# Hybrid SSD, top-k attention and pooling layer with a feed-forward network

A Trainium2 kernel in Tile, and a series of changes to it. Each change is traced through the code, then its result is given.

The kernel runs one layer over 512 tokens of 1,024 features: a norm, an input projection, SSD, top-128 attention and causal pooling branches, gated merging, an output projection, a feed-forward network and a final norm. Projection operands are split into a float32r part by `ACT.copy` or a scaled `ACT.activation` and a remainder by a subtraction, and `product` sums three matmuls per k-block in one PSUM bank. Branch work is written as generators held in `Stream` objects, which `tick()` steps between projection matmuls; the TensorE queue keeps the traced order under `manual_schedule`, and the waits between engines follow from tracked reads and writes of tiles. In the SSD branch `dt_prep` stores transposed cumulative decays in `acsT`, rounded values in rows 0 to 31 and remainders in rows 32 to 47. `sel` adds row h to row 32+h, so the `seg` matmul spreads one head's decays over the partitions, and the `ebc` matmul those of two heads over 64 partitions each.

## The inputs

The reference program's inputs, by name, type and shape:

~~~text
x: float32 [1, 512, 1024]
norm1_w: float32 [1, 1024]
w_in: float32 [1, 1024, 7252]
conv_w: float32 [1, 4, 1536]
conv_b: float32 [1, 1536]
dt_bias: float32 [1, 16]
a_log: float32 [1, 16]
d_skip: float32 [1, 16]
ssd_norm_w: float32 [1, 1024]
pool_w: float32 [1, 4, 128, 128]
pool_scale: float32 [1, 512]
w_up_ssd: float32 [1, 1024, 1024]
w_up_attn: float32 [1, 512, 1024]
w_up_pool: float32 [1, 512, 1024]
w_out: float32 [1, 1024, 1024]
norm2_w: float32 [1, 1024]
w_ffn_in: float32 [1, 1024, 5632]
w_ffn_out: float32 [1, 2816, 1024]
final_norm_w: float32 [1024]
~~~

## The kernel

This version passes the check below.

~~~python
from contextlib import ExitStack
import concourse.bass as bass
import concourse.tile as tile
from concourse import mybir
from concourse._compat import with_exitstack
from concourse.masks import make_identity
F32 = mybir.dt.float32
R32 = mybir.dt.float32r
AF = mybir.ActivationFunctionType
OP = mybir.AluOpType
P = 128
T = 512
D = 1024
NT = T // P
KD = D // P
EPS = 1e-6
RD = D ** -0.5
Z0, XBC0, DT0, Q0, K0, V0, QI0, KI0, U0, G0 = 0, 1024, 2560, 2576, 3088, 3216, 3344, 3600, 3668, 4180
FH = 2816
NH = FH // P
TOPK = 128
NEG = -3.0e38
BIG = float(2 ** 100)
LEAD = 3.0
LAG = 0.3
NLAG = 5.5
DEPTH = 1
SKEW = 2
SHARE = 0
ORDER = ("gate2", "xbc", "z")
RAW = 0.08
SLOTS = {"xn": 4, "yA": 2, "yP": 8, "A": 12, "T1": 4, "T2": 8, "th": 3, "xbc": 12, "m": 8}
class _Clock:
    def __init__(self):
        self.pe = 0.0
        self.end = 0.0
        self.chain = False
        self.busy = {}
    def take(self, eng, cost):
        if eng == "PE":
            self.pe += cost
            return
        at = max(self.busy.get(eng, 0.0), self.pe, self.end if self.chain else 0.0) + cost
        self.busy[eng] = at
        if self.chain:
            self.end = at
def _free(ap):
    n = 1
    for d in ap.shape[1:]:
        n *= d
    return n
class _Engine:
    def __init__(self, name, eng, clock):
        self.name, self.eng, self.clock = name, eng, clock
    def __getattr__(self, op):
        fn = getattr(self.eng, op)
        name, clock = self.name, self.clock
        def call(*args, **kw):
            aps = [a for a in list(args) + list(kw.values()) if hasattr(a, "shape") and hasattr(a, "dtype")]
            n = max(_free(a) for a in aps)
            if name == "PE":
                if op == "transpose":
                    c = 0.109
                else:
                    rhs = kw["rhs"]
                    n = _free(rhs)
                    c = max(n / 2400.0, 0.107) if rhs.dtype == R32 else 2 * max(n / 1200.0, 0.107)
            elif name == "DVE":
                c = (n + 65) / 960.0 + (RAW if clock.chain else 0.0)
            elif name == "ACT":
                c = 0.1 + n / 1090.0
            else:
                c = 0.1 + n * 0.00217
            clock.take(name, c)
            return fn(*args, **kw)
        return call
@with_exitstack
def kernel_body(
    ctx: ExitStack,
    tc: tile.TileContext,
    x: bass.AP,
    norm1_w: bass.AP,
    w_in: bass.AP,
    conv_w: bass.AP,
    conv_b: bass.AP,
    dt_bias: bass.AP,
    a_log: bass.AP,
    d_skip: bass.AP,
    ssd_norm_w: bass.AP,
    pool_w: bass.AP,
    pool_scale: bass.AP,
    w_up_ssd: bass.AP,
    w_up_attn: bass.AP,
    w_up_pool: bass.AP,
    w_out: bass.AP,
    norm2_w: bass.AP,
    w_ffn_in: bass.AP,
    w_ffn_out: bass.AP,
    final_norm_w: bass.AP,
    out: bass.AP,
):
    nc = tc.nc
    clk = _Clock()
    PE, ACT = _Engine("PE", nc.tensor, clk), _Engine("ACT", nc.scalar, clk)
    DVE, POOL = _Engine("DVE", nc.vector, clk), _Engine("POOL", nc.gpsimd, clk)
    SP, AQ = nc.sync, nc.scalar
    cpool = ctx.enter_context(tc.tile_pool(name="consts", bufs=1))
    wpool = ctx.enter_context(tc.tile_pool(name="weights", bufs=3))
    spool = ctx.enter_context(tc.tile_pool(name="slots", bufs=1))
    tiny = ctx.enter_context(tc.tile_pool(name="tiny", bufs=2))
    psum = ctx.enter_context(tc.tile_pool(name="psum", bufs=4, space=bass.MemoryType.PSUM))
    ctx.enter_context(tc.manual_schedule(engines={mybir.EngineType.PE}))
    streams = []
    class Stream:
        def __init__(self, gens, width, urgent=False):
            self.gens, self.width, self.live, self.urgent = list(gens), width, [], urgent
            streams.append(self)
        def refill(self):
            while self.gens and len(self.live) < self.width:
                self.live.append([self.gens.pop(0), 0.0])
        def step(self, force=False):
            self.refill()
            order = sorted(self.live, key=lambda e: e[1]) if force else self.live
            for ent in order:
                if ent[1] <= clk.pe or force:
                    clk.pe = max(clk.pe, ent[1])
                    clk.chain, clk.end = True, clk.pe
                    mark = clk.pe
                    try:
                        got = next(ent[0])
                    except StopIteration:
                        self.live.remove(ent)
                        self.refill()
                        got = None
                    clk.chain = False
                    if got == "wait":
                        ent[1] = clk.pe + 0.2
                        continue
                    ent[1] = clk.pe if got == "now" else max(clk.end, clk.pe) + LAG
                    return True
            return False
        def done(self):
            return not self.gens and not self.live
    def tick():
        behind = clk.busy.get("DVE", 0.0) - clk.pe > LEAD
        for st in list(streams):
            if st.done():
                streams.remove(st)
            elif (st.urgent or not behind) and st.step():
                return
    def need(st):
        while not st.done():
            if not st.step(force=True):
                clk.pe += 0.2
        if st in streams:
            streams.remove(st)
    uid = [0]
    def nm(s):
        uid[0] += 1
        return f"{s}_{uid[0]}"
    def const(shape, name, dtype=F32):
        return cpool.tile(shape, dtype, name=name, tag=name)
    def slot(tag, name, dtype=F32, shape=(P, T)):
        return spool.tile(list(shape), dtype, name=nm(name), tag=tag, bufs=SLOTS[tag])
    def small(shape, name, bufs=2, dtype=F32):
        return tiny.tile(list(shape), dtype, name=nm(name), tag=name, bufs=bufs)
    def pmm(name="mm"):
        return psum.tile([P, T], F32, name=nm(name), tag="mm")
    def paux(name="aux"):
        return psum.tile([P, T], F32, name=nm(name), tag="aux")
    def row_bcast(ap, n):
        return bass.AP(tensor=ap.tensor, offset=ap.offset, ap=[[0, P], [1, n]])
    def tsl(t):
        return slice(t * P, (t + 1) * P)
    def load_cols(parts, nk):
        raw = wpool.tile([P, 2048], F32, name=nm("raw"), tag="raw", bufs=2)
        width = 2048 // nk
        rv = raw.rearrange("p (k n) -> p k n", k=nk)
        o = 0
        for ap, c0, n in parts:
            SP.dma_start(rv[:, :, o:o + n], ap[:, c0:c0 + n].rearrange("(k p) n -> p k n", p=P))
            o += n
        assert o <= width
        return rv
    turn, share = [0], [0]
    def split_w(src, shape, eng=None):
        h = wpool.tile([P, D], R32, name=nm("wh"), tag="wh")
        l = wpool.tile([P, D], R32, name=nm("wl"), tag="wl")
        if len(shape) == 3:
            n = shape[1] * shape[2]
            h = h[:, :n].rearrange("p (k n) -> p k n", k=shape[1])
            l = l[:, :n].rearrange("p (k n) -> p k n", k=shape[1])
        if eng is None:
            turn[0] += 1
            eng = POOL if share[0] and turn[0] % share[0] == 0 else DVE
        ACT.copy(h, src)
        eng.tensor_tensor(l, src, h, op=OP.subtract)
        return h, l
    def split(src, h, l):
        ACT.copy(h, src)
        DVE.tensor_tensor(l, src, h, op=OP.subtract)
    def product(ps, wh, wl, xh, xl, nk, c=slice(0, T)):
        for k in range(nk):
            a, b = (wh(k), wl(k)) if callable(wh) else (wh[:, k, :], wl[:, k, :])
            PE.matmul(ps[:, c], lhsT=a, rhs=xh(k)[:, c], start=(k == 0), stop=False)
            PE.matmul(ps[:, c], lhsT=a, rhs=xl(k)[:, c], start=False, stop=False)
            PE.matmul(ps[:, c], lhsT=b, rhs=xh(k)[:, c], start=False, stop=(k == nk - 1))
            tick()
    halves = (slice(0, T // 2), slice(T // 2, T))
    win = w_in[0]
    xf = x[0]
    ones = const([P, P], "ones")
    POOL.memset(ones, 1.0)
    n1r = wpool.tile([1, D], F32, name="n1r", tag="wl")
    SP.dma_start(n1r, norm1_w[0:1, :])
    warm = const([P, 1], "warm")
    ACT.activation(warm, ones[:, 0:1], AF.Sqrt)
    xb = [slot("yA", "xb", shape=(P, 2, D)) for _ in range(2)]
    def load_x(t):
        SP.dma_start(xb[t // 2][:, t % 2, :], xf[tsl(t), :])
    load_x(0)
    load_x(1)
    raw0 = wpool.tile([P, KD, 256], F32, name=nm("raw"), tag="raw", bufs=2)
    def load_part(dst, c0, n):
        SP.dma_start(dst, win[:, c0:c0 + n].rearrange("(k p) n -> p k n", p=P))
    load_part(raw0[:, :, 0:P], QI0, P)
    load_x(2)
    load_part(raw0[:, :, P:2 * P], QI0 + P, P)
    load_x(3)
    raw1 = load_cols([(win, KI0, 112), (win, DT0, 16), (win, K0, 128)], KD)
    ident = const([P, P], "ident")
    make_identity(nc, ident)
    stats = [None]
    def rstd_of(st):
        ms = small([P, 1], "ms")
        DVE.scalar_tensor_tensor(ms, st[:, 0:1], EPS, st[:, 1:2], OP.add, OP.add)
        stats[0] = DVE.reciprocal(ms, ms).ins
        rs = small([P, 1], "rs")
        ACT.activation(rs, ms, AF.Sqrt)
        return rs
    def to_feature_major(src, hs, ls, t, get):
        for g in range(2):
            ps = get("tr")
            for i in range(4):
                PE.transpose(ps[:, tsl(i)], src(4 * g + i), ident)
            pv = ps.rearrange("p (k t) -> p k t", k=4)
            split(pv, hs[g][:, :, tsl(t)], ls[g][:, :, tsl(t)])
            yield "now"
    xnh = [slot("xn", "xnh", R32, (P, 4, T)) for _ in range(2)]
    xnl = [slot("xn", "xnl", R32, (P, 4, T)) for _ in range(2)]
    n1p = [pmm("n1p"), pmm("n1p")]
    for hf in range(2):
        PE.matmul(n1p[hf], lhsT=ones[0:1, :], rhs=n1r[:, hf * T:hf * T + T], start=True, stop=True)
    def norm1(t):
        xt = xb[t // 2][:, t % 2, :]
        st = small([P, 2], "st2")
        for hf in range(2):
            sq = slot("th", "sqj")
            ACT.activation(sq, xt[:, hf * T:hf * T + T], AF.Square, scale=RD, accum_out=st[:, hf:hf + 1])
        rs = rstd_of(st)
        for hf in range(2):
            xs = xt[:, hf * T:hf * T + T]
            DVE.scalar_tensor_tensor(xs, xs, rs, n1p[hf], OP.mult, OP.mult)
        yield
        yield from to_feature_major(lambda k: xt[:, k * P:(k + 1) * P], xnh, xnl, t, paux)
    need(Stream([norm1(0), norm1(1)], 2))
    norm_rest = Stream([norm1(2), norm1(3)], 2)
    def xh(k):
        return xnh[k // 4][:, k % 4, :]
    def xl(k):
        return xnl[k // 4][:, k % 4, :]
    ratio = const([P, 4, 16], "ratio")
    POOL.iota(ratio, pattern=[[0, 4], [1, 16]], base=1, channel_multiplier=0, allow_small_or_imprecise_dtypes=True)
    negc = const([P, P], "negc")
    POOL.memset(negc, 0.0)
    POOL.affine_select(negc, negc, pattern=[[-1, P]], compare_op=OP.is_ge, fill=NEG, base=0, channel_multiplier=1)
    triu = const([P, P], "triu")
    POOL.memset(triu, 1.0)
    POOL.affine_select(triu, triu, pattern=[[1, P]], compare_op=OP.is_ge, fill=0.0, base=0, channel_multiplier=-1)
    def c_dskip(f):
        return vcol[:, f:f + 1]
    def c_conv(i, f):
        return vcol[:, 8 + i * 12 + f:9 + i * 12 + f]
    def c_convb(f):
        return vcol[:, 56 + f:57 + f]
    def c_ssd(f):
        return vcol[:, 68 + f:69 + f]
    def c_pool(f):
        return vcol[:, 76 + f:77 + f]
    pending = []
    def flush(keep=0):
        while len(pending) > keep:
            w, body = pending.pop(0)
            body(w)
    def job(splitter, body):
        pending.append((splitter(), body))
        flush(DEPTH)
    def proj_job(src, evac):
        def body(w):
            ps = pmm()
            product(ps, *w, xh, xl, KD)
            evac(ps)
        job(lambda: split_w(src, (P, KD, P)), body)
    def stack(src, tag, name):
        outs = []
        for a in range(2):
            o = slot(tag, name, R32)
            hi, lo = slice(a * 64, a * 64 + 64), slice(64 - a * 64, 128 - a * 64)
            ACT.copy(o[hi, :], src[hi, :])
            DVE.tensor_tensor(o[lo, :], src[hi, :], o[hi, :], op=OP.subtract)
            outs.append(o)
        return outs
    def double(src, a, tag, name):
        h = slot(tag, name, R32)
        l = slot(tag, name, R32)
        hi, lo = slice(a * 64, a * 64 + 64), slice(64 - a * 64, 128 - a * 64)
        ACT.copy(h[hi, :], src[hi, :])
        ACT.copy(h[lo, :], src[hi, :])
        DVE.tensor_tensor(l[hi, :], src[hi, :], h[hi, :], op=OP.subtract)
        ACT.copy(l[lo, :], l[hi, :])
        return h, l
    def dot64(ps, qs, b, kk, w):
        PE.matmul(ps[:, :w], lhsT=qs[:, tsl(b)], rhs=kk[0][:, :w], start=True, stop=False)
        PE.matmul(ps[:, :w], lhsT=qs[:, tsl(b)], rhs=kk[1][:, :w], start=False, stop=True)
    first = [split_w(r, (P, KD, P), e) for r, e in ((raw0[:, :, tsl(0)], POOL), (raw0[:, :, tsl(1)], POOL), (raw1[:, :, tsl(0)], DVE))]
    share[0] = SHARE
    fps = [pmm() for _ in range(3)]
    for c in halves:
        for (wh, wl), ps in zip(first, fps):
            product(ps, wh, wl, xh, xl, KD, c)
        need(norm_rest)
    dsk = const([8, 2], "dsk")
    SP.dma_start(dsk, d_skip[0].rearrange("(a b) -> a b", b=2))
    vrow = slot("T1", "vrow", shape=(80, P))
    DVE.tensor_copy(vrow[0:8, :].rearrange("a (b c) -> a b c", b=2), dsk[:, :, None].to_broadcast([8, 2, 64]))
    SP.dma_start(vrow[8:56, :], conv_w[0].rearrange("i (f p) -> (i f) p", p=P))
    SP.dma_start(vrow[56:68, :], conv_b[0].rearrange("(f p) -> f p", p=P))
    SP.dma_start(vrow[68:76, :], ssd_norm_w[0].rearrange("(f p) -> f p", p=P))
    SP.dma_start(vrow[76:80, :], pool_scale[0].rearrange("(f p) -> f p", p=P))
    dtb = const([P, 16], "dtb")
    SP.dma_start(dtb, row_bcast(dt_bias, 16))
    expA = const([P, 16], "expA")
    SP.dma_start(expA, row_bcast(a_log, 16))
    sel = const([48, 16], "sel", R32)
    DVE.tensor_tensor(sel, ident[0:48, 0:16], ident[0:48, 32:48], op=OP.add)
    DVE.reciprocal(ratio, ratio)
    for g in range(4):
        DVE.tensor_scalar(ratio[:, g, :], ratio[:, g, :], float(2 << g), None, OP.mult)
    vps = paux("vps")
    PE.transpose(vps[:, 0:80], vrow, ident[0:80, 0:80])
    vcol = const([P, 80], "vcol")
    DVE.tensor_copy(vcol, vps[:, 0:80])
    DVE.tensor_scalar(vcol[:, 8:76], vcol[:, 8:76], 0.5, None, OP.mult)
    qi = stack(fps[0], "yP", "qi") + stack(fps[1], "yP", "qi")
    kd = slot("T1", "kd")
    ACT.copy(kd, fps[2])
    ki = double(fps[2], 0, "yP", "ki")
    wis = const([P, NT, 4], "wis")
    dt = const([P, NT, 16], "dt")
    def kd_tokens():
        yield
        ps = paux("kdt")
        for t in range(NT):
            PE.transpose(ps[:, tsl(t)], kd[:, tsl(t)], ident)
        pv = ps.rearrange("p (t f) -> p t f", t=NT)
        DVE.tensor_scalar(wis, pv[:, :, 64:68], 0.0625, None, OP.mult)
        DVE.tensor_tensor(dt, pv[:, :, 112:128], dtb[:, None, :].to_broadcast([P, NT, 16]), op=OP.add)
        yield
    def scores(b, sc):
        w = (b + 1) * P
        for h in range(4):
            ps = paux("score")
            dot64(ps, qi[h], b, ki, w)
            if h == 0:
                DVE.tensor_scalar(sc[:, :w], ps[:, :w], 0.0, wis[:, b, 0:1], OP.max, OP.mult)
            else:
                r = slot("T1", "relu")
                ACT.activation(r[:, :w], ps[:, :w], AF.Relu)
                DVE.scalar_tensor_tensor(sc[:, :w], r[:, :w], wis[:, b, h:h + 1], sc[:, :w], OP.mult, OP.add)
            yield
        DVE.tensor_tensor(sc[:, b * P:w], sc[:, b * P:w], negc, op=OP.add)
        yield
    def topk(b, sc):
        w = (b + 1) * P
        wk = slot("T1", "work")
        top = small([P, TOPK], "top", 1)
        cur = sc
        for i in range(TOPK // 8):
            DVE.max(out=top[:, i * 8:i * 8 + 8], in_=cur[:, :w])
            if i < TOPK // 8 - 1:
                DVE.match_replace(out=wk[:, :w], in_to_replace=top[:, i * 8:i * 8 + 8], in_values=cur[:, :w], imm_value=NEG)
                cur = wk
            yield
        thr = top[:, TOPK - 1:TOPK]
        need = small([P, 1], "need")
        DVE.tensor_scalar(wk[:, :TOPK], top, thr, 0.0, OP.is_equal, OP.add, accum_out=need)
        DVE.tensor_scalar(need, need, BIG, None, OP.mult)
        DVE.tensor_scalar(wk[:, :w], sc[:, :w], thr, BIG, OP.is_equal, OP.mult)
        DVE.tensor_scalar(sc[:, :w], sc[:, :w], thr, BIG, OP.is_gt, OP.mult)
        pre = slot("T1", "pre")
        DVE.tensor_tensor_scan(out=pre[:, :w], data0=wk[:, :w], data1=wk[:, :w], initial=0.0, op0=OP.add, op1=OP.bypass)
        DVE.scalar_tensor_tensor(wk[:, :w], pre[:, :w], need, wk[:, :w], OP.is_le, OP.mult)
        DVE.scalar_tensor_tensor(sc[:, :w], wk[:, :w], -BIG, sc[:, :w], OP.add, OP.add)
        picked.add(b)
        yield
    def dt_prep():
        n = NT * 16
        dv = dt.rearrange("p c h -> p (c h)")
        tc.keep_in_program_order(ACT.activation(expA, expA, AF.Exp))
        ab = small([P, n], "sp0", 1)
        DVE.scalar_tensor_tensor(ab, dv, -1.0, dv, OP.mult, OP.max)
        e = small([P, n], "sp1", 1)
        ACT.activation(e, ab, AF.Exp, scale=-1.0)
        den = ab
        DVE.tensor_scalar(den, e, 2.0, None, OP.add)
        DVE.reciprocal(den, den)
        s = e
        DVE.tensor_tensor(s, e, den, op=OP.mult)
        z = den
        DVE.tensor_tensor(z, s, s, op=OP.mult)
        q = small([P, n], "sp2", 1)
        DVE.tensor_scalar(q, z, 1.0 / 15.0, None, OP.mult)
        for c in (13.0, 11.0, 9.0, 7.0, 5.0, 3.0):
            DVE.scalar_tensor_tensor(q, q, 1.0 / c, z, OP.add, OP.mult)
        DVE.scalar_tensor_tensor(q, q, 1.0, s, OP.add, OP.mult)
        DVE.tensor_scalar(dv, dv, 0.0, None, OP.max)
        DVE.scalar_tensor_tensor(dv, q, 2.0, dv, OP.mult, OP.add)
        a = small([P, NT, 16], "sa", 1)
        DVE.scalar_tensor_tensor(a, dt, -1.0, expA[:, None, :].to_broadcast([P, NT, 16]), OP.mult, OP.mult)
        a3 = small([P, NT, 3, 16], "a3", 1)
        DVE.tensor_copy(a3, a[:, :, None, :].to_broadcast([P, NT, 3, 16]))
        av = a.rearrange("p c h -> p (c h)")
        yield
        ps = paux("acs")
        PE.matmul(ps[:, 0:n], lhsT=triu, rhs=av, start=True, stop=True)
        acv = acs.rearrange("p c h -> p (c h)")
        DVE.tensor_copy(acv, ps[:, 0:n])
        DVE.tensor_scalar(nacs.rearrange("p c h -> p (c h)"), acv, -1.0, None, OP.mult)
        yield
        ps = paux("alast")
        PE.matmul(ps[:, 0:n], lhsT=ones, rhs=av, start=True, stop=True)
        ACT.activation(dch.rearrange("p c h -> p (c h)"), ps[:, 0:n], AF.Exp)
        dec = small([P, n], "sp1", 1)
        DVE.tensor_tensor(dec, ps[:, 0:n], acv, op=OP.subtract)
        ACT.activation(decay.rearrange("p c h -> p (c h)"), dec, AF.Exp)
        yield
        ps = paux("acsT")
        for c in range(NT):
            PE.matmul(ps[0:48, tsl(c)], lhsT=a3[:, c].rearrange("p r h -> p (r h)"), rhs=triu, start=True, stop=True)
        ACT.copy(acsT, ps[0:48, :])
        DVE.tensor_tensor(acsT[32:48, :], ps[32:48, :], acsT[32:48, :], op=OP.subtract)
        yield
    acs = const([P, NT, 16], "acs")
    nacs = const([P, NT, 16], "nacs")
    dch = const([P, NT, 16], "dch")
    decay = const([P, NT, 16], "decay")
    acsT = const([48, T], "acsT", R32)
    bias = [None] + [slot("A", "bias") for _ in range(3)]
    picked = {0}
    Stream([kd_tokens()] + [scores(b, bias[b]) for b in range(1, NT)] + [dt_prep()]
           + [topk(b, bias[b]) for b in range(1, NT)], 1)
    pw = slot("m", "poolw", shape=(P, 4, P))
    AQ.dma_start(pw, pool_w[0].rearrange("g c d -> c g d"))
    pwh = slot("m", "poolwh", R32, (P, 4, P))
    pwl = slot("m", "poolwl", R32, (P, 4, P))
    split(pw, pwh, pwl)
    yph, ypl = [None] * 4, [None] * 4
    def pool_evac(g):
        def evac(ps):
            u = slot("m", "u")
            ACT.copy(u, ps)
            src = u
            for i in range(g + 1):
                sh = 1 << i
                dst = slot("m", "win")
                POOL.tensor_tensor(dst[:, sh:], src[:, sh:], src[:, :T - sh], op=OP.add)
                POOL.tensor_copy(dst[:, :sh], src[:, :sh])
                src = dst
            wdt = 2 << g
            POOL.tensor_tensor(src[:, :wdt], src[:, :wdt], ratio[:, g, :wdt], op=OP.mult)
            def mix():
                yield
                DVE.scalar_tensor_tensor(u, src, 1.0 / wdt, u, OP.mult, OP.subtract)
                uh = slot("m", "uh", R32)
                ul = slot("m", "ul", R32)
                split(u, uh, ul)
                yield
                ps = paux("mix")
                PE.matmul(ps, lhsT=pwh[:, g, :], rhs=uh, start=True, stop=False)
                PE.matmul(ps, lhsT=pwh[:, g, :], rhs=ul, start=False, stop=False)
                PE.matmul(ps, lhsT=pwl[:, g, :], rhs=uh, start=False, stop=True)
                h = slot("yP", "yph", R32)
                l = slot("yP", "ypl", R32)
                ACT.activation(h, ps, AF.Copy, scale=c_pool(g))
                DVE.scalar_tensor_tensor(l, ps, c_pool(g), h, OP.mult, OP.subtract)
                yph[g], ypl[g] = h, l
                yield
            mixes.append(Stream([mix()], 1))
            mixes[-1].refill()
            mixes[-1].live[0][1] = clk.pe + 1.0 + 1.5 * (g + 1)
        return evac
    mixes = []
    for j in range(2):
        raw = load_cols([(win, U0 + 256 * j, 256)], KD)
        for s in range(2):
            proj_job(raw[:, :, tsl(s)], pool_evac(2 * j + s))
    def k_evac(ps):
        kT.extend(double(ps, g, "T2", "kT") for g in range(2))
    def v_evac(ps):
        vT = slot("T1", "vT")
        ACT.copy(vT, ps)
        def tokens():
            yield
            p2 = paux("vt")
            for t in range(NT):
                PE.transpose(p2[:, tsl(t)], vT[:, tsl(t)], ident)
            ACT.copy(vv, p2)
            yield
        Stream([tokens()], 1)
    kT, qT = [], []
    vv = slot("A", "vv")
    proj_job(raw1[:, :, tsl(1)], k_evac)
    raw = load_cols([(win, V0, 128)], KD)
    proj_job(raw[:, :, tsl(0)], v_evac)
    for i in range(2):
        raw = load_cols([(win, Q0 + 256 * i, 256)], KD)
        for j in range(2):
            proj_job(raw[:, :, tsl(j)], lambda ps: qT.extend(stack(ps, "A", "qT")))
    yah = slot("yA", "yah", R32, (P, 4, T))
    yal = slot("yA", "yal", R32, (P, 4, T))
    att = [{} for _ in range(NT)]
    def head(b, h):
        while b not in picked:
            yield "wait"
        w = (b + 1) * P
        g = h // 4
        at = att[b]
        if not at:
            at.update(mx=small([P, 8], "mx"), sm=small([P, 8], "sm"), n=0)
        mx, sm = at["mx"], at["sm"]
        ps = paux("logit")
        dot64(ps, qT[h], b, kT[g], w)
        lg = slot("T2", "lg")
        DVE.tensor_tensor_reduce(out=lg[:, :w], in0=ps[:, :w], in1=bias[b][:, :w] if b else negc, scale=1.0, scalar=NEG,
                                 op0=OP.add, op1=OP.max, accum_out=mx[:, h:h + 1])
        DVE.tensor_scalar(mx[:, h:h + 1], mx[:, h:h + 1], -0.125, None, OP.mult)
        ACT.activation(lg[:, :w], lg[:, :w], AF.Exp, bias=mx[:, h:h + 1], scale=0.125, accum_out=sm[:, h:h + 1])
        yield
        ps = paux("ptr")
        for kb in range(b + 1):
            PE.transpose(ps[:, tsl(kb)], lg[:, tsl(kb)], ident)
        pt = slot("T2", "pt")
        ACT.copy(pt[:, :w], ps[:, :w])
        yield
        if "yp" not in at:
            at["yp"] = paux("yatt")
        for kb in range(b + 1):
            PE.matmul(at["yp"][:, h * 64:h * 64 + 64], lhsT=pt[:, tsl(kb)], rhs=vv[:, kb * P + g * 64:kb * P + g * 64 + 64],
                      start=(kb == 0), stop=(kb == b))
        at["n"] += 1
    def close(b):
        at = att[b]
        while at.get("n", 0) < 8:
            yield "wait"
        rc = small([P, 8], "rcs")
        DVE.reciprocal(rc, at["sm"])
        yt = slot("T2", "yt")
        DVE.tensor_tensor(yt.rearrange("p (h d) -> p h d", h=8), at["yp"].rearrange("p (h d) -> p h d", h=8),
                          rc[:, :, None].to_broadcast([P, 8, 64]), op=OP.mult)
        yield
        ps = paux("ytr")
        for i in range(4):
            PE.transpose(ps[:, tsl(i)], yt[:, tsl(i)], ident)
        pv = ps.rearrange("p (k t) -> p k t", k=4)
        split(pv, yah[:, :, tsl(b)], yal[:, :, tsl(b)])
        yield
    def att_gens():
        for b in range(NT):
            for h in range(8):
                yield head(b, h)
            yield close(b)
    att_st = Stream(att_gens(), 3)
    merged = [None] * KD
    def gate_merge(br, w_up, nk, yh, yl, ready):
        wd = 2048 // nk
        ths, raws = {}, {}
        def gate(f):
            if f % 2 == 0:
                raws["g"] = load_cols([(win, G0 + br * D + f * P, 256)], KD)
            def evac(ps):
                ths[f] = slot("th", "gth")
                ACT.activation(ths[f], ps, AF.Tanh, scale=0.5)
            proj_job(raws["g"][:, :, tsl(f % 2)], evac)
        def up(f):
            if (f * P) % wd == 0:
                raws["u"] = load_cols([(w_up[0], f * P, wd)], nk)
            o = (f * P) % wd
            def body(w):
                ready()
                pu = pmm("up")
                product(pu, *w, yh, yl, nk)
                th = ths[f]
                if merged[f] is None:
                    merged[f] = slot("m", "merged")
                    DVE.scalar_tensor_tensor(merged[f], th, 1.0, pu, OP.add, OP.mult)
                else:
                    DVE.scalar_tensor_tensor(th, th, 1.0, pu, OP.add, OP.mult)
                    if br == 0:
                        DVE.tensor_tensor(merged[f], merged[f], th, op=OP.add)
                        finish_merged(f)
                    else:
                        POOL.tensor_tensor(merged[f], merged[f], th, op=OP.add)
            job(lambda: split_w(raws["u"][:, :, o:o + P], (P, nk, P)), body)
        for f in range(KD + SKEW):
            if f < KD:
                gate(f)
            if f >= SKEW:
                up(f - SKEW)
    def mixes_ready():
        for st in mixes:
            need(st)
    xbc = [None] * 12
    def conv_evac(f):
        def evac(ps):
            hv = slot("xbc", "xbc")
            tap = slot("th", "tap")
            ACT.activation(hv, ps, AF.Identity, bias=c_convb(f), scale=c_conv(3, f))
            ACT.activation(tap[:, :T - 3], ps[:, :T - 3], AF.Copy, scale=c_conv(0, f))
            for i in (2, 1):
                sh = 3 - i
                DVE.scalar_tensor_tensor(hv[:, sh:], ps[:, :T - sh], c_conv(i, f), hv[:, sh:], OP.mult, OP.add)
            POOL.tensor_tensor(hv[:, 3:], hv[:, 3:], tap[:, :T - 3], op=OP.add)
            th = slot("th", "cth")
            ACT.activation(th, hv, AF.Tanh)
            DVE.scalar_tensor_tensor(hv, th, 1.0, hv, OP.add, OP.mult)
            xbc[f] = hv
        return evac
    zs = [None] * KD
    ssq = []
    ctx_g = [dict(xdt=[], hst=[None]) for _ in range(2)]
    def h8(ap):
        return ap.rearrange("p (h d) -> p h d", h=8)
    def b8(ap, c, g):
        return ap[:, c, 8 * g:8 * g + 8][:, :, None].to_broadcast([P, 8, 64])
    def ssd_group(g):
        G = ctx_g[g]
        BT, CT = xbc[8 + g], xbc[10 + g]
        G["selp"] = slot("T2", "selp", R32, (48, 4, P))
        DVE.tensor_copy(G["selp"].rearrange("a b (c d) -> a (b c) d", d=64),
                        sel[:, 8 * g:8 * g + 8][:, :, None].to_broadcast([48, 8, 64]))
        ps = paux("btr")
        for c in range(NT):
            PE.transpose(ps[:, tsl(c)], BT[:, tsl(c)], ident)
        btok = slot("A", "btok")
        ACT.copy(btok, ps)
        G["btok"] = btok
        ps = paux("cbt")
        for c in range(NT):
            PE.matmul(ps[:, tsl(c)], lhsT=BT[:, tsl(c)], rhs=CT[:, tsl(c)], start=True, stop=True)
        cbt = slot("A", "cbt")
        DVE.tensor_tensor(cbt.rearrange("p (c t) -> p c t", c=NT), ps.rearrange("p (c t) -> p c t", c=NT),
                          triu[:, None, :].to_broadcast([P, NT, P]), op=OP.mult)
        G["cbt"] = cbt
        for c in range(NT):
            yield
            ps = paux("xtr")
            for i in range(4):
                PE.transpose(ps[:, tsl(i)], xbc[4 * g + i][:, tsl(c)], ident)
            xd = slot("A", "xdt")
            DVE.tensor_tensor(h8(xd), h8(ps), b8(dt, c, g), op=OP.mult)
            G["xdt"].append(xd)
            if c == NT - 1:
                break
            xdd = slot("T1", "xdd")
            POOL.tensor_tensor(h8(xdd), h8(xd), b8(decay, c, g), op=OP.mult)
            yield
            ps = paux("state")
            PE.matmul(ps, lhsT=btok[:, tsl(c)], rhs=xdd, start=True, stop=True)
            hn = slot("T2", "hst")
            if c == 0:
                ACT.copy(hn, ps)
            else:
                POOL.tensor_tensor(h8(hn), h8(G["hst"][c]), b8(dch, c, g), op=OP.mult)
                DVE.tensor_tensor(hn, hn, ps, op=OP.add)
            G["hst"].append(hn)
    def ssd_pair(f):
        g, pr = divmod(f, 4)
        G = ctx_g[g]
        while len(G["xdt"]) < NT:
            yield "wait"
        while zs[f] is None:
            yield "wait"
        CT, xT = xbc[10 + g], xbc[f]
        L = []
        for hh in range(2):
            j = 2 * f + hh
            ps = paux("seg")
            PE.matmul(ps, lhsT=sel[:, j:j + 1].to_broadcast([48, P]), rhs=acsT, start=True, stop=True)
            l = slot("T1", "L")
            DVE.tensor_tensor(l.rearrange("p (c t) -> p c t", c=NT), ps.rearrange("p (c t) -> p c t", c=NT),
                              acs[:, :, j:j + 1].to_broadcast([P, NT, P]), op=OP.min)
            for c in range(NT):
                ACT.activation(l[:, tsl(c)], l[:, tsl(c)], AF.Exp, bias=nacs[:, c, j:j + 1])
            DVE.tensor_tensor(l, l, G["cbt"], op=OP.mult)
            L.append(l)
            yield
        ps = paux("ebc")
        PE.matmul(ps[:, P:], lhsT=G["selp"][:, pr, :], rhs=acsT[:, P:], start=True, stop=True)
        E = slot("T1", "E")
        ACT.activation(E[:, P:], ps[:, P:], AF.Exp)
        yd = paux("yd")
        for hh in range(2):
            jl = 2 * pr + hh
            for c in range(NT):
                PE.matmul(yd[hh * 64:hh * 64 + 64, tsl(c)], lhsT=G["xdt"][c][:, jl * 64:jl * 64 + 64], rhs=L[hh][:, tsl(c)],
                          start=True, stop=True)
        DVE.scalar_tensor_tensor(xT, xT, c_dskip(f), yd, OP.mult, OP.add)
        yo = paux("yo")
        for c in range(1, NT):
            PE.matmul(yo[:, tsl(c)], lhsT=G["hst"][c][:, tsl(pr)], rhs=CT[:, tsl(c)], start=True, stop=True)
        DVE.tensor_tensor(E[:, P:], E[:, P:], yo[:, P:], op=OP.mult)
        POOL.tensor_tensor(xT[:, P:], xT[:, P:], E[:, P:], op=OP.add)
        DVE.tensor_tensor(xT, xT, zs[f], op=OP.mult)
        sq = slot("T1", "sq")
        ACT.activation(sq, xT, AF.Square)
        if f == 0:
            ssq.append(sq)
        else:
            POOL.tensor_tensor(sq, sq, ssq[0], op=OP.add)
            ssq[0] = sq
        yield
    ysh, ysl = [], []
    def ssd_norm():
        yield
        ps = paux("ssq")
        for t in range(NT):
            PE.matmul(ps[:, t:t + 1], lhsT=ssq[0][:, tsl(t)], rhs=ones[:, 0:1], start=True, stop=True)
        rt = small([P, NT], "rt", 1)
        DVE.tensor_scalar(rt, ps[:, 0:NT], 0.25 / D, EPS, OP.mult, OP.add)
        DVE.reciprocal(rt, rt)
        ACT.activation(rt, rt, AF.Sqrt)
        clk.end += 0.3
        yield
        rp = paux("rstd")
        for t in range(NT):
            PE.matmul(rp[:, tsl(t)], lhsT=rt[:, t:t + 1].to_broadcast([P, P]), rhs=ident, start=True, stop=True)
        for f in range(KD):
            yz = xbc[f]
            DVE.scalar_tensor_tensor(yz, yz, c_ssd(f), rp, OP.mult, OP.mult)
            h = slot("yP", "ysh", R32)
            l = slot("A", "ysl", R32)
            split(yz, h, l)
            ysh.append(h)
            ysl.append(l)
            if f % 2:
                yield
    def z_evac(f):
        def evac(ps):
            th = slot("th", "zth")
            ACT.activation(th, ps, AF.Tanh, scale=0.5)
            zt = slot("yP", "zs")
            DVE.scalar_tensor_tensor(zt, th, 1.0, ps, OP.add, OP.mult)
            zs[f] = zt
        return evac
    def ssd_gens():
        while not att_st.done() or any(v is None for v in xbc):
            yield "wait"
        pairs = Stream([ssd_pair(f) for f in range(KD)], 2)
        ssd_state["pairs"] = pairs
        for g in range(2):
            for x_ in ssd_group(g):
                yield x_
        while not pairs.done():
            yield "wait"
        for x_ in ssd_norm():
            yield x_
    ssd_state = {}
    def att_ready():
        need(att_st)
    def ssd_ready():
        while not ssd_st.done():
            if "pairs" in ssd_state and not ssd_state["pairs"].done():
                if not ssd_state["pairs"].step(force=True):
                    ssd_st.step(force=True)
            else:
                ssd_st.step(force=True)
    def gate2_section():
        gate_merge(2, w_up_pool, 4, lambda k: yph[k], lambda k: ypl[k], mixes_ready)
    def xbc_section():
        for j in (4, 5, 0, 1, 2, 3):
            raw = load_cols([(win, XBC0 + 256 * j, 256)], KD)
            for s in range(2):
                proj_job(raw[:, :, tsl(s)], conv_evac(2 * j + s))
    def z_section():
        for j in range(4):
            raw = load_cols([(win, Z0 + 256 * j, 256)], KD)
            for s in range(2):
                proj_job(raw[:, :, tsl(s)], z_evac(2 * j + s))
    for name in ORDER:
        {"gate2": gate2_section, "xbc": xbc_section, "z": z_section}[name]()
        if name == "xbc":
            ssd_st = Stream([ssd_gens()], 1)
    share[0] = 0
    gate_merge(1, w_up_attn, 4, lambda k: yah[:, k, :], lambda k: yal[:, k, :], att_ready)
    mgh = [None] * KD
    mgl = [None] * KD
    mgb = []
    def finish_merged(f):
        if f % 4 == 0:
            mgb.append(slot("yA", "mgh", R32, (P, 4, T)))
        mgh[f] = mgb[f // 4][:, f % 4, :]
        mgl[f] = slot("T1" if f < 4 else "T2", "mgl", R32)
        ACT.activation(mgh[f], merged[f], AF.Copy, scale=0.5)
        DVE.scalar_tensor_tensor(mgl[f], merged[f], 0.5, mgh[f], OP.mult, OP.subtract)
    gate_merge(0, w_up_ssd, 8, lambda k: ysh[k], lambda k: ysl[k], ssd_ready)
    flush()
    def start_now(gen):
        st = Stream([gen], 1, urgent=True)
        at = clk.pe
        st.step(force=True)
        if st.live:
            st.live[0][1] = at + NLAG
        return st
    def token_major(w, nk, ah, al, tail, done, ahead=None):
        acc = {}
        for t in range(NT):
            for hf in range(2):
                acc[t, hf] = pmm("acc") if t < 2 else paux("acc")
        keep = []
        def term(t, k, wh, wl, hfs=(0, 1)):
            a, b = ah(k)[:, tsl(t)], al(k)[:, tsl(t)]
            for hf in hfs:
                cs = slice(hf * T, hf * T + T)
                PE.matmul(acc[t, hf], lhsT=a, rhs=wh[:, cs], start=(k == 0), stop=False)
                PE.matmul(acc[t, hf], lhsT=a, rhs=wl[:, cs], start=False, stop=False)
            for hf in hfs:
                cs = slice(hf * T, hf * T + T)
                PE.matmul(acc[t, hf], lhsT=b, rhs=wh[:, cs], start=False, stop=(k == nk - 1))
            tick()
        for k in range(nk):
            if k % 2 == 0:
                raw = wpool.tile([P, 2, D], F32, name=nm("raw"), tag="raw", bufs=2)
                SP.dma_start(raw, w[k * P:(k + 2) * P, :].rearrange("(k p) n -> p k n", p=P))
            wh, wl = split_w(raw[:, k % 2, :], (P, D))
            if k < nk - tail:
                for t in range(NT):
                    term(t, k, wh, wl)
            else:
                keep.append((k, wh, wl))
        if ahead is not None:
            ahead()
        for t in range(NT):
            if t < NT - 1:
                for k, wh, wl in keep:
                    term(t, k, wh, wl)
            else:
                for hf in range(2):
                    for k, wh, wl in keep:
                        term(t, k, wh, wl, (hf,))
            done(t, acc[t, 0], acc[t, 1])
    xr = [[slot("xbc", "xr") for _ in range(2)] for _ in range(NT)]
    for t in range(NT):
        for hf in range(2):
            SP.dma_start(xr[t][hf], xf[tsl(t), hf * T:hf * T + T])
    def load_row(ap, name):
        rows = [slot("xbc", name) for _ in range(2)]
        for hf in range(2):
            AQ.dma_start(rows[hf], bass.AP(tensor=ap.tensor, offset=ap.offset + hf * T, ap=[[0, P], [1, T]]))
        return rows
    n2row = load_row(norm2_w, "n2row")
    fnrow = load_row(final_norm_w, "fnrow")
    hnh = [slot("xn", "hnh", R32, (P, 4, T)) for _ in range(2)]
    hnl = [slot("xn", "hnl", R32, (P, 4, T)) for _ in range(2)]
    def residual(t, a0, a1, row, last):
        st = small([P, 2], "st2")
        ys = []
        for hf, a in ((0, a0), (1, a1)):
            if last and hf == 0:
                with tc.issue_after(stats[0]):
                    DVE.tensor_tensor(xr[t][hf], a, xr[t][hf], op=OP.add)
            else:
                DVE.tensor_tensor(xr[t][hf], a, xr[t][hf], op=OP.add)
            ACT.activation(a, xr[t][hf], AF.Square, scale=RD, accum_out=st[:, hf:hf + 1])
            y = slot("m", "rows")
            (DVE if last or (row is fnrow and hf) else POOL).tensor_tensor(y, xr[t][hf], row[hf], op=OP.mult)
            ys.append(y)
        rs = rstd_of(st)
        for hf in range(2):
            if row is fnrow and hf == 1:
                DVE.tensor_scalar(ys[hf], ys[hf], rs, None, OP.mult)
            else:
                ACT.activation(ys[hf], ys[hf], AF.Copy, scale=rs)
        return ys
    def after_out(t, a0, a1):
        hn = residual(t, a0, a1, n2row, False)
        yield
        yield from to_feature_major(lambda k: hn[k // 4][:, tsl(k % 4)], hnh, hnl, t, pmm if t < 2 else paux)
    wfi = w_ffn_in[0]
    early, fraw = {}, []
    def parted(src):
        hs, ls = [], []
        for g in range(2):
            tag = "yP" if len(early) < 2 else "A"
            h, l = slot(tag, "eh", R32), slot(tag, "el", R32)
            hv, lv = h.rearrange("p (k n) -> p k n", k=4), l.rearrange("p (k n) -> p k n", k=4)
            split(src[:, 4 * g:4 * g + 4, :], hv, lv)
            hs.append(hv)
            ls.append(lv)
        return lambda k: hs[k // 4][:, k % 4, :], lambda k: ls[k // 4][:, k % 4, :]
    def early_weights():
        ra = load_cols([(wfi, 0, 256)], KD)
        rb = load_cols([(wfi, FH, 256)], KD)
        fraw.extend((ra, rb))
        for key, r in ((("a", 0), ra[:, :, tsl(0)]), (("b", 0), rb[:, :, tsl(0)]), (("a", 1), ra[:, :, tsl(1)])):
            early[key] = parted(r)
    norms2 = []
    token_major(w_out[0], KD, lambda k: mgh[k], lambda k: mgl[k], 3,
                lambda t, a0, a1: norms2.append(start_now(after_out(t, a0, a1))), ahead=early_weights)
    for st in norms2[:2]:
        need(st)
    def hh(k):
        return hnh[k // 4][:, k % 4, :]
    def hl(k):
        return hnl[k // 4][:, k % 4, :]
    hidh, hidl, hbig = [], [], []
    for j in range(NH // 2):
        if j:
            ra = load_cols([(wfi, 256 * j, 256)], KD)
            rb = load_cols([(wfi, FH + 256 * j, 256)], KD)
        else:
            ra, rb = fraw
            for key in early:
                early[key] = (pmm("f"), *early[key])
            for c in halves:
                for ps, wh, wl in early.values():
                    product(ps, wh, wl, hh, hl, KD, c)
                for st in norms2[2:]:
                    need(st)
        for s in range(2):
            i = 2 * j + s
            pab = []
            for key, r in ((("a", i), ra), (("b", i), rb)):
                if key in early:
                    pab.append(early[key][0])
                    continue
                wh, wl = split_w(r[:, :, tsl(s)], (P, KD, P))
                ps = pmm("f")
                product(ps, wh, wl, hh, hl, KD)
                pab.append(ps)
            pa, pb = pab
            sa = slot("th", "silu")
            ACT.activation(sa, pa, AF.Silu)
            DVE.tensor_tensor(sa, sa, pb, op=OP.mult)
            if 14 <= i < 18:
                if i == 14:
                    hbig = [slot("yA", "hidb", R32, (P, 4, T)) for _ in range(2)]
                h, l = hbig[0][:, i - 14, :], hbig[1][:, i - 14, :]
            else:
                tag = "m" if i < 4 else "yP" if i < 8 else "A" if i < 14 else "T1" if i < 20 else "T2"
                h = slot(tag, "hidh", R32)
                l = slot(tag, "hidl", R32)
            split(sa, h, l)
            hidh.append(h)
            hidl.append(l)
    of = out[0]
    def after_ffn(t, a0, a1):
        ys = residual(t, a0, a1, fnrow, t == NT - 1)
        for hf in range(2):
            (SP, AQ)[hf].dma_start(of[tsl(t), hf * T:hf * T + T], ys[hf])
    token_major(w_ffn_out[0], NH, lambda k: hidh[k], lambda k: hidl[k], 3, after_ffn)
_INS = ['x', 'norm1_w', 'w_in', 'conv_w', 'conv_b', 'dt_bias', 'a_log', 'd_skip', 'ssd_norm_w', 'pool_w', 'pool_scale',
        'w_up_ssd', 'w_up_attn', 'w_up_pool', 'w_out', 'norm2_w', 'w_ffn_in', 'w_ffn_out', 'final_norm_w']
_OUTS = [((1, 512, 1024), 'float32')]
def kernel(**inputs):
    import numpy as _np
    import concourse.bacc as _bacc
    import concourse.tile as _tile
    from concourse import mybir as _mybir
    from concourse.bass_utils import run_bass_kernel_spmd as _run
    nc = _bacc.Bacc("TRN2", target_bir_lowering=False, num_devices=1)
    arrays, args = {}, []
    for name in _INS:
        a = _np.ascontiguousarray(inputs[name])
        arrays[f"in_{name}_dram"] = a
        args.append(nc.dram_tensor(f"in_{name}_dram", a.shape, _mybir.dt.from_np(a.dtype), kind="ExternalInput").ap())
    for i, (shape, dtype) in enumerate(_OUTS):
        dt = _mybir.dt.from_np(_np.dtype(dtype))
        args.append(nc.dram_tensor(f"out_{i}_dram", shape, dt, kind="ExternalOutput").ap())
    with _tile.TileContext(nc) as tc:
        kernel_body(tc, *args)
    r = _run(nc, [arrays], core_ids=[0])
    return r.results[0]["out_0_dram"]
~~~

## The check

Each version is built for the chip and then run in the instruction-level simulator with its race detector on. The run must end, and the outputs must be finite and agree with the reference within bounds. A version can fail by a data race (a PSUM bank conflict among them), a semaphore race, a deadlock, NaN or inf, wrong values, a read of memory that it has not written, or a refusal by the build. The simulator fills memory that was never written with NaN and refuses most reads of bytes that still belong to an earlier tile. Tile gives a tile its slot at its first write; tiles of one tag take their slots in the order in which the code first writes them, while other ready work may be reordered; a deadlock over slots is found when the kernel is built.

## Change 1, to the kernel above

~~~diff
--- before.py
+++ after.py
@@ -341,8 +341,9 @@
     SP.dma_start(dtb, row_bcast(dt_bias, 16))
     expA = const([P, 16], "expA")
     SP.dma_start(expA, row_bcast(a_log, 16))
-    sel = const([48, 16], "sel", R32)
-    DVE.tensor_tensor(sel, ident[0:48, 0:16], ident[0:48, 32:48], op=OP.add)
+    sel = const([P, 16], "sel", R32)
+    POOL.memset(sel.bitcast(F32), 0.0)
+    DVE.tensor_tensor(sel[0:48, :], ident[0:48, 0:16], ident[0:48, 32:48], op=OP.add)
     DVE.reciprocal(ratio, ratio)
     for g in range(4):
         DVE.tensor_scalar(ratio[:, g, :], ratio[:, g, :], float(2 << g), None, OP.mult)
@@ -447,14 +448,15 @@
         ps = paux("acsT")
         for c in range(NT):
             PE.matmul(ps[0:48, tsl(c)], lhsT=a3[:, c].rearrange("p r h -> p (r h)"), rhs=triu, start=True, stop=True)
-        ACT.copy(acsT, ps[0:48, :])
+        ACT.copy(acsT[0:48, :], ps[0:48, :])
         DVE.tensor_tensor(acsT[32:48, :], ps[32:48, :], acsT[32:48, :], op=OP.subtract)
         yield
     acs = const([P, NT, 16], "acs")
     nacs = const([P, NT, 16], "nacs")
     dch = const([P, NT, 16], "dch")
     decay = const([P, NT, 16], "decay")
-    acsT = const([48, T], "acsT", R32)
+    acsT = const([P, T], "acsT", R32)
+    POOL.memset(acsT.bitcast(F32), 0.0)
     bias = [None] + [slot("A", "bias") for _ in range(3)]
     picked = {0}
     Stream([kd_tokens()] + [scores(b, bias[b]) for b in range(1, NT)] + [dt_prep()]
@@ -645,9 +647,9 @@
     def ssd_group(g):
         G = ctx_g[g]
         BT, CT = xbc[8 + g], xbc[10 + g]
-        G["selp"] = slot("T2", "selp", R32, (48, 4, P))
+        G["selp"] = slot("T2", "selp", R32, (P, 4, P))
         DVE.tensor_copy(G["selp"].rearrange("a b (c d) -> a (b c) d", d=64),
-                        sel[:, 8 * g:8 * g + 8][:, :, None].to_broadcast([48, 8, 64]))
+                        sel[:, 8 * g:8 * g + 8][:, :, None].to_broadcast([P, 8, 64]))
         ps = paux("btr")
         for c in range(NT):
             PE.transpose(ps[:, tsl(c)], BT[:, tsl(c)], ident)
@@ -695,7 +697,7 @@
         for hh in range(2):
             j = 2 * f + hh
             ps = paux("seg")
-            PE.matmul(ps, lhsT=sel[:, j:j + 1].to_broadcast([48, P]), rhs=acsT, start=True, stop=True)
+            PE.matmul(ps, lhsT=sel[:, j:j + 1].to_broadcast([P, P]), rhs=acsT, start=True, stop=True)
             l = slot("T1", "L")
             DVE.tensor_tensor(l.rearrange("p (c t) -> p c t", c=NT), ps.rearrange("p (c t) -> p c t", c=NT),
                               acs[:, :, j:j + 1].to_broadcast([P, NT, P]), op=OP.min)
@@ -709,9 +711,9 @@
         E = slot("T1", "E")
         ACT.activation(E[:, P:], ps[:, P:], AF.Exp)
         yd = paux("yd")
-        for hh in range(2):
-            jl = 2 * pr + hh
-            for c in range(NT):
+        for c in range(NT):
+            for hh in range(2):
+                jl = 2 * pr + hh
                 PE.matmul(yd[hh * 64:hh * 64 + 64, tsl(c)], lhsT=G["xdt"][c][:, jl * 64:jl * 64 + 64], rhs=L[hh][:, tsl(c)],
                           start=True, stop=True)
         DVE.scalar_tensor_tensor(xT, xT, c_dskip(f), yd, OP.mult, OP.add)
~~~

The change widens `sel`, `acsT` and `selp` from 48 to 128 partitions, zero-fills `sel` and `acsT` through an F32 bitcast, contracts the `seg` and `ebc` matmuls over 128 rows, and makes `c` the outer `yd` loop. Two things are to be checked: whether rows 48 to 127 of both matmul operands are zero when read, and whether each `yd` matmul leaves the other half's finished columns intact.

`POOL.memset(sel.bitcast(F32), 0.0)` fills all 128 rows with a 4-byte dtype of the same size, and the `DVE.tensor_tensor` after it writes `sel[0:48, :]` only. `selp` is then copied from all 128 rows of `sel`. `POOL.memset(acsT.bitcast(F32), 0.0)` is traced before the `Stream` that holds `dt_prep()` is built. Later, `dt_prep` writes `acsT[0:48, :]` and `acsT[32:48, :]`, rows the memset also wrote, so both are ordered behind it. Rows 48 to 127 therefore hold 0.0 on both sides, and the 80 extra products are 0 × 0.

`yd` is 512 × 4 = 2,048 bytes per partition, one bank. The matmuls of `hh` 0 write partitions 0 to 63, quadrants 0 and 1; those of `hh` 1 write quadrants 2 and 3. The Trainium skill's page "PSUM — Partial Sum Buffer" says that a group's first matmul clears written bits, not data, in its bank and only in the quadrants it writes. The other half is untouched, and the eight blocks are each written once, so nothing accumulates on a cleared bit. `DVE.scalar_tensor_tensor` reads complete values.

Verdict: it passes the check.

Result: the version passed the check.

## Change 2, to the kernel above

~~~diff
--- before.py
+++ after.py
@@ -709,9 +709,9 @@
         E = slot("T1", "E")
         ACT.activation(E[:, P:], ps[:, P:], AF.Exp)
         yd = paux("yd")
-        for hh in range(2):
-            jl = 2 * pr + hh
-            for c in range(NT):
+        for c in range(NT):
+            for hh in range(2):
+                jl = 2 * pr + hh
                 PE.matmul(yd[hh * 64:hh * 64 + 64, tsl(c)], lhsT=G["xdt"][c][:, jl * 64:jl * 64 + 64], rhs=L[hh][:, tsl(c)],
                           start=True, stop=True)
         DVE.scalar_tensor_tensor(xT, xT, c_dskip(f), yd, OP.mult, OP.add)
~~~

The change swaps the two loops around the `yd` matmuls in `ssd_pair`, so that `c` is outer and `hh` is inner. Two things are to be checked: whether each matmul with `start=True` leaves the blocks of `yd` already written in that bank intact, and whether every block of `yd` is still written from its own `xdt` and `L` slices before `DVE.scalar_tensor_tensor` reads it.

`yd = paux("yd")` is one [P, T] F32 tile, 2,048 bytes per partition, so all eight blocks share one bank. Each matmul has `start=True, stop=True`; `hh` 0 writes partitions 0 to 63 and `hh` 1 writes 64 to 127. The Trainium skill's page "PSUM — Partial Sum Buffer" states that such a start clears written bits over the bank in the 32-partition quadrants the matmul writes, while the data stays readable. The matmul for `c` 1, `hh` 0 thus clears bits over columns 0 to 127 of its own half and changes no value there. No block is written twice, so no matmul depends on a cleared bit.

`jl = 2 * pr + hh` now stands in the inner loop and is computed before every matmul. The pairs (c, hh) number 4 × 2 = 8, and each names `G["xdt"][c]`, `jl * 64` and `L[hh][:, tsl(c)]`. `L` received both entries in the loop above, and `while len(G["xdt"]) < NT` held the generator until four `xdt` tiles existed. The eight 64 × 128 blocks cover 128 × 512, and `DVE.scalar_tensor_tensor` follows all of them as a tracked reader of `yd`.

Verdict: it passes the check.

Result: the version passed the check.

## Change 3, to the kernel above

~~~diff
--- before.py
+++ after.py
@@ -454,7 +454,8 @@
     nacs = const([P, NT, 16], "nacs")
     dch = const([P, NT, 16], "dch")
     decay = const([P, NT, 16], "decay")
-    acsT = const([48, T], "acsT", R32)
+    acsT = const([P, T], "acsT", R32)
+    POOL.memset(acsT, 0.0)
     bias = [None] + [slot("A", "bias") for _ in range(3)]
     picked = {0}
     Stream([kd_tokens()] + [scores(b, bias[b]) for b in range(1, NT)] + [dt_prep()]
~~~

The change declares `acsT` with 128 partitions instead of 48 and zero-fills it with a `POOL.memset` on the R32 tile itself. Two things are to be checked: whether `POOL.memset` accepts a float32r destination, and whether `ACT.copy(acsT, ps[0:48, :])` and the `seg` and `ebc` matmuls that read `acsT` have operands with matching partition counts.

`acsT` is declared with `R32`, which is `mybir.dt.float32r`, and `POOL.memset(acsT, 0.0)` hands that tile over with its own dtype. The kernel's other memsets go to `ones`, `negc` and `triu`, all F32 by the default of `const`; its float32r tiles are filled by copies, activations and tensor operations. MEMSET has no float32r output form. The wrapper's `call` only adds a cost to the clock and passes the same tile to `nc.gpsimd.memset`, so the instruction is rejected as it is created.

A second fault sits at the other place. `ACT.copy(acsT, ps[0:48, :])` would pair 128 destination partitions with 48 source partitions. The `seg` and `ebc` matmuls would contract `sel` and `selp`, 48 partitions each, against 128 rows of `acsT`.

The memset is met first. It is a direct statement of `kernel_body`, whereas `dt_prep` is a generator whose body starts only when a `Stream` steps it, and that `Stream` is created some lines below. The build is refused at the memset.

Verdict: the build refuses it.

Result: the version was refused by the build.

~~~text
AssertionError: memset: ap has dtype dt.float32r, which MEMSET cannot write (the compiler back end fails NEFF generation with NCC_IXCG864, an ISA check); memset a float32 bitcast of the access pattern instead, ap.bitcast(dt.float32), which fills it with the constant's float32 bits (a float32r matmul truncates the low 12 mantissa bits of whatever the tile holds)
  line 991, in kernel: kernel_body(tc, *args)
  line 458, in kernel_body: POOL.memset(acsT, 0.0)
  line 75, in call: return fn(*args, **kw)
~~~
